# A change to a kernel

A Trainium2 kernel in Tile for eight cores. Each change is traced through the code before it is run; then its result is given, and at the end why.

## The inputs

From the reference program:

~~~python
D_MODEL = 1024
BATCH = 1
SEQ = 1024
DEPTH = 1
MIX_WIDTH = D_MODEL
HEAD_DIM = 64
NSA_HEADS = 8
NSA_KV_GROUPS = 2
HEADS_PER_GROUP = NSA_HEADS // NSA_KV_GROUPS
NSA_WIDTH = NSA_HEADS * HEAD_DIM
KV_WIDTH = NSA_KV_GROUPS * HEAD_DIM
CONV_WIDTH = MIX_WIDTH - NSA_WIDTH
CONV_GROUPS = CONV_WIDTH // HEAD_DIM
CONV_K = 3
CMP_STRIDE = 16
CMP_BLOCK = 2 * CMP_STRIDE
CMP_HIDDEN = 128
SLC_BLOCK = 64
SLC_TOPK = 8
WINDOW = 256
Q_BLOCK = 64
FORCE_BONUS = 1.0e4
N_BUCKETS = 32
MAX_DISTANCE = 128
MEM_HEADS = 4
MEM_HEAD_DIM = 64
MEM_WIDTH = MEM_HEADS * MEM_HEAD_DIM
MEM_LEN = 256
FFN_HIDDEN = -(-8 * D_MODEL // (3 * 256)) * 256
RMS_EPS = 1e-6
NEG_INF = -1e30
IN_SIZES = (NSA_WIDTH,) + (KV_WIDTH,) * 6 + (3 * NSA_HEADS,) + (CONV_WIDTH,) * 3
IN_WIDTH = sum(IN_SIZES)
IN_SPLITS = tuple(int(s) for s in np.cumsum(IN_SIZES)[:-1])
kernel_name = "hymba_nsa_shortconv_hybrid"
_drawn_inputs = setup_float32
def setup_float32(seed: int = 0) -> dict:
    key = jax.random.key(0)
    ks = jax.random.split(key, 24)
    f32 = jnp.float32
    nrm = lambda k, shape, fan_in: jax.random.normal(k, shape, f32) * fan_in ** -0.5
    gain = lambda k, shape: 1.0 + 0.05 * jax.random.normal(k, shape, f32)
    return {
        "x": jax.random.normal(ks[0], (BATCH, SEQ, D_MODEL), f32),
        "mem": jax.random.normal(ks[1], (BATCH, MEM_LEN, D_MODEL), f32),
        "rel_bias": 0.3 * jax.random.normal(ks[2], (NSA_HEADS, N_BUCKETS), f32),
        "norms": gain(ks[3], (DEPTH, 6, D_MODEL)),
        "mem_norm": gain(ks[4], (DEPTH, D_MODEL)),
        "gn_nsa": gain(ks[5], (DEPTH, NSA_WIDTH)),
        "gn_conv": gain(ks[6], (DEPTH, CONV_WIDTH)),
        "w_in": nrm(ks[7], (DEPTH, D_MODEL, IN_WIDTH), D_MODEL),
        "w_out": nrm(ks[8], (DEPTH, MIX_WIDTH, D_MODEL), MIX_WIDTH),
        "cmp_pe": 0.1 * jax.random.normal(ks[9], (DEPTH, CMP_BLOCK, HEAD_DIM), f32),
        "cmp_k_w1": nrm(ks[10], (DEPTH, CMP_BLOCK * HEAD_DIM, CMP_HIDDEN), CMP_BLOCK * HEAD_DIM),
        "cmp_k_w2": nrm(ks[11], (DEPTH, CMP_HIDDEN, HEAD_DIM), CMP_HIDDEN),
        "cmp_v_w1": nrm(ks[12], (DEPTH, CMP_BLOCK * HEAD_DIM, CMP_HIDDEN), CMP_BLOCK * HEAD_DIM),
        "cmp_v_w2": nrm(ks[13], (DEPTH, CMP_HIDDEN, HEAD_DIM), CMP_HIDDEN),
        "conv_w": nrm(ks[14], (DEPTH, CONV_K, CONV_WIDTH), CONV_K),
        "mem_wq": nrm(ks[15], (DEPTH, D_MODEL, MEM_WIDTH), D_MODEL),
        "mem_wkv": nrm(ks[16], (DEPTH, D_MODEL, 2 * MEM_WIDTH), D_MODEL),
        "mem_wo": nrm(ks[17], (DEPTH, MEM_WIDTH, D_MODEL), MEM_WIDTH),
        "ffn_wg": nrm(ks[18], (DEPTH, D_MODEL, FFN_HIDDEN), D_MODEL),
        "ffn_wu": nrm(ks[19], (DEPTH, D_MODEL, FFN_HIDDEN), D_MODEL),
        "ffn_wd": nrm(ks[20], (DEPTH, FFN_HIDDEN, D_MODEL), FFN_HIDDEN),
    }
def setup_float32(seed=0):
    import zlib
    import numpy as np
    out = dict(_drawn_inputs(seed))
    spreads = {}
    factors = {}
    for name, (base, spread) in spreads.items():
        noise = np.random.default_rng([zlib.crc32(name.encode()), seed]).standard_normal(out[name].shape)
        drawn = base * np.exp(spread * noise) if base else spread * noise
        out[name] = __import__('jax').numpy.asarray(drawn.astype(out[name].dtype))
    for name, factor in factors.items():
        out[name] = (out[name] * factor).astype(out[name].dtype)
    return out
def setup_inputs():
    return {k: jnp.asarray(v).astype(jnp.bfloat16) for k, v in setup_float32(0).items()}
~~~

## The kernel

This version passes the check below. Parts that the changes do not touch are left out, as marked.

~~~python
import math
import numpy as np
import ml_dtypes
import concourse.bass as bass
from concourse import mybir
from concourse.libnrt import PhysicalAddress, physical_to_logical_core_id
from concourse.replica_groups import get_dma_mask_from_physical
BF = mybir.dt.bfloat16
F32 = mybir.dt.float32
ACT = mybir.ActivationFunctionType
ALU = mybir.AluOpType
AX = mybir.AxisListType
NEG = -1e30
NB16 = ml_dtypes.bfloat16
BOFF = 1040
BLEN = 2048
def input_shard_spec():
    return {}
def _bucket(dist):
    n = np.maximum(dist, 0)
    nf = np.maximum(n, 1).astype(np.float32)
    large = 16 + (np.log(nf / np.float32(16)) / np.float32(math.log(128 / 16)) * np.float32(16)).astype(np.int32)
    large = np.minimum(large, 31)
    return np.where(n < 16, n, large)
def _tables():
    ident = np.eye(128, dtype=np.float32)
# ... lines 27 to 42 left out
    q = np.arange(128)
    for pid in range(8):
        for jr in range(16):
            j = jr + 2 * pid - 14
            cur = 14 + (q >= 64)
            valid = (j >= 0) & (jr <= cur)
            forced = (j == 0) | (jr == cur) | (jr == cur - 1)
            inv = np.where(valid, 0.0, NEG)
            tab[pid, :, jr] = np.where(valid, np.where(forced, 1e4, 0.0), NEG)
            tab[pid, :, 16 + jr] = inv
            if 0 <= j < 16:
                ovr[pid, 0:63, jr] = ov[:, j]
                ovr[pid, 64:127, jr] = ov[:, j]
        tab[pid, :, 32] = (128 * pid + q >= 31)
        tab[pid, :, 33] = NEG if pid < 1 else 0.0
        tab[pid, :, 34] = 1.0
        if pid == 0:
            tab[pid, 0:2, 34] = 0.0
        kk = q[:, None]
        qq = q[None, :]
        msk[pid] = np.where(kk <= qq, NEG, 0.0)
        if pid < 2:
            msk[pid] = NEG
    return ident, oh, ind, tab, msk, ovr
def kernel(tc, ins, outs):
    nc = tc.nc
    from contextlib import ExitStack
    es = ExitStack()
    E = mybir.EngineType
    with es:
        with tc.manual_schedule(engines={E.PE, E.Activation, E.DVE, E.SP, E.Pool}):
            x3, ev = _body(tc, nc, ins, outs, es)
        _tail(tc, nc, outs, x3, ev)
def _body(tc, nc, ins, outs, es):
# ... lines 77 to 85 left out
    d_ind = nc.inline_tensor(ind_np.astype(NB16), name="t_ind")
    pid = nc.partition_id()
    V, S, G, T, SY = nc.vector, nc.scalar, nc.gpsimd, nc.tensor, nc.sync
    cst = es.enter_context(tc.sbuf_pool(name="cst", bufs=1))
    wk = es.enter_context(tc.sbuf_pool(name="wk", bufs=2))
    wp = es.enter_context(tc.sbuf_pool(name="wp", bufs=12))
    ps_ctx = tc.psum_pool(name="ps", bufs=2)
    ps = ps_ctx.__enter__()
    dr = es.enter_context(tc.tile_pool(name="dr", bufs=1, space=bass.MemoryType.DRAM))
    def s1(name):
        return ps.tile([128, 512], F32, name=name, tag="s1")
    def s2(name):
        return ps.tile([128, 1024], F32, name=name, tag="s2")
    def so(name):
        return ps.tile([128, 512], F32, name=name, tag="o")
    def sT(name):
        return ps.tile([128, 1024], BF, name=name, tag="s1")
    SYNC = mybir.DependencyInfo(mybir.DependencyClass.Sync, mybir.DependencyReason.DATA)
    def after(a, b):
        tc.add_manual_dep(a.ins, b.ins.name, SYNC, reason="order")
    wq_list = []
    def wdma(out, in_, lag=3):
        d = SY.dma_start(out=out, in_=in_)
        if len(wq_list) >= lag:
            after(d, wq_list[-lag])
        wq_list.append(d)
        return d
    def ct(name, shape, dt=BF, tag=None):
        return cst.tile(shape, dt, name=name, tag=tag or name)
# ... lines 115 to 122 left out
    S.preload_act_table_set("natural_log_exp_and_others")
    SY.dma_start(out=xm[:], in_=x[bass.ds(pid * 128, 128), :])
    SY.dma_start(out=cpk[:], in_=d_pack[bass.ds(pid, 1), :, :].rearrange("a p c -> (a p) c"))
    oh = ct("oh", [33, BLEN], tag="biasP")
    SY.dma_start(out=oh[:], in_=d_oh[:, :])
    mine0 = ct("mine0", [128, 2, 2, 128], tag="mine0")
    for v, nm in enumerate(("cmp_k_w1", "cmp_v_w1")):
        SY.dma_start(out=mine0[:, v], in_=ins[nm][0, bass.ds(pid * 256, 256), :].rearrange("(c p) h -> p c h", p=128))
    xh = ct("xh", [18, 1024], tag="C")
    S.dma_start(out=xh[0:2, :], in_=x[bass.ds((pid * 128 + 1022) % 1024, 2), :])
    S.dma_start(out=xh[2:18, :], in_=x[bass.ds((pid * 128 + 128) % 1024, 16), :])
    colsA = ct("colsA", [48, 128])
    S.dma_start(out=colsA[:], in_=ins["norms"][0].rearrange("r (k p) -> (r k) p", p=128))
    rbT = ct("rbT", [33, 8])
    G.memset(rbT[32:33, :], 1.0)
    G.dma_start(out=rbT[0:32, :], in_=ins["rel_bias"].rearrange("h b -> b h"), allow_slow_non_contiguous=True)
    colsP = ct("colsP", [16, 128])
    G.dma_start(out=colsP[:], in_=ins["cmp_pe"][0].rearrange("(c r) d -> c (r d)", r=2))
    colsB = ct("colsB", [28, 128])
    w_in = ins["w_in"][0].rearrange("(k p) c -> p k c", p=128)
    def wt(shape, name):
        return wp.tile(shape, BF, name=name, tag="w")
    wkvA = wt([128, 8, 256], "wkvA")
    dA = SY.dma_start(out=wkvA[:], in_=w_in[:, :, 512:768])
    wkvh = []
    cw1 = wt([128, 8, 512], "cw1")
    every1 = ct("every1", [128, 15, 512], tag="ev")
    every2 = ct("every2", [64, 8, 32])
    every3 = ct("everym", [128, 8, 128])
    cc_ctx = tc.collective(replica_groups=[list(range(8))], shared_outs=[cw1[:], every1[:, 7:15, :], every2[:], every3[:]], sems=5)
    cc = cc_ctx.__enter__()
    cc.remote_dma_broadcast_einops(cw1[:], mine0.rearrange("p v c h -> p (v c h)"), remote_sem=cc.sems[3], repeat="R p f -> S p R f")
    G.dma_start(out=colsB[0:8, :], in_=ins["mem_norm"][0].rearrange("(k p) -> k p", p=128))
    G.dma_start(out=colsB[8:12, :], in_=ins["gn_nsa"][0].rearrange("(k p) -> k p", p=128))
    G.dma_start(out=colsB[12:16, :], in_=ins["gn_conv"][0].rearrange("(k p) -> k p", p=128))
    G.dma_start(out=colsB[16:28, :], in_=ins["conv_w"][0].rearrange("r (k p) -> (r k) p", p=128))
    cw2 = ct("cw2", [128, 2, 64])
    G.dma_start(out=cw2[:, 0, :], in_=ins["cmp_k_w2"][0])
    G.dma_start(out=cw2[:, 1, :], in_=ins["cmp_v_w2"][0])
    mrow = ct("mrow", [32, 1024], tag="vsel")
    G.dma_start(out=mrow[:], in_=ins["mem"][0, bass.ds(pid * 32, 32), :])
    kaug = ct("kaug", [80, 2, 8, 128])
    V.memset(every1[:, 0:7, :].bitcast(mybir.dt.uint32), 0)
    rhsC = ct("rhsC", [128, 2, 128])
    V.memset(rhsC[:], 0.0)
    wz = ct("wz", [128, 512])
    V.memset(wz[:], 0.0)
    def warm(ap, n):
        for _ in range(n):
            T.matmul(ap, lhsT=wz[:, 0:128], rhs=wz[:], start=True, stop=True, skip_group_check=True)
    eps = ct("eps", [128, 1], F32)
    V.memset(eps[:], 1e-6)
    ones = ct("ones", [128, 1])
    V.memset(ones[:], 1.0)
    pwz = so("pwz")
    warm(pwz[:], 5)
    kvP = ct("kvP", [128, 2, 3, 72])
    V.memset(kvP[:, :, 2, :], 0.0)
    junk = ct("junk", [128, 1024])
    mss = ct("mss", [128, 1], F32)
    junk2 = ct("junk2", [128, 512])
    def mean_sq(name, src, W, P=128):
        ss = ct(name, [128, 2], F32)
        H = src.shape[1] // 2
        S.activation(junk[0:P, 0:H], src[:, 0:H], ACT.Square, scale=1.0 / math.sqrt(W), accum_out=ss[0:P, 0:1])
        V.scalar_tensor_tensor(junk2[0:P, 0:H], src[:, H:2 * H], 1.0 / W, src[:, H:2 * H], ALU.mult, ALU.mult, accum_out=ss[0:P, 1:2])
        V.tensor_scalar(ss[0:P, 1:2], ss[0:P, 1:2], 1e-6, None, ALU.add)
        return ss
    def rs_of(name, ss, P=128, a=0):
        r = ct(name, [128, 1], F32)
        t = ct(name + "t", [128, 1], F32)
        S.activation(t[0:P], ss[0:P, a:a + 1], ACT.Ln, bias=ss[0:P, 1 - a:2 - a])
        S.activation(r[0:P], t[0:P], ACT.Exp, scale=-0.5)
        return r, t
    bsb = ct("bsb", [8, BLEN], tag="H")
    pb01 = s2("pb01")
    for i in range(2):
        T.matmul(pb01[0:8, i * 512:i * 512 + 512], lhsT=rbT[:], rhs=oh[:, i * 512:(i + 1) * 512], start=True, stop=True)
    pb2, pb3 = so("pb2"), so("pb3")
    for i, t in ((2, pb2), (3, pb3)):
        T.matmul(t[0:8, 0:512], lhsT=rbT[:], rhs=oh[:, i * 512:(i + 1) * 512], start=True, stop=True)
    rx, _ = rs_of("rx", mean_sq("ssx", xm, 1024))
    xn = ct("xn", [128, 1024], tag="A")
    V.tensor_scalar(xn[:], xm[:], rx[:], None, ALU.mult)
    ssh = mean_sq("ssh", xh[0:18, :], 1024, 18)
    S.copy(bsb[:, 0:1024], pb01[0:8, :])
    rh, _ = rs_of("rh", ssh, 18)
    colsT = ct("colsT", [128, 96], F32)
# ... lines 211 to 223 left out
    for k in range(5, 8):
        S.activation(xT[:, k, 2:130], pxb[:, (k - 5) * 128:(k - 4) * 128], ACT.Copy, scale=colsT[:, k:k + 1])
    S.copy(bsb[:, 1024:1536], pb2[0:8, :])
    S.copy(bsb[:, 1536:2048], pb3[0:8, :])
    pxh = sT("pxh")
    pxhv = pxh[:, 0:144].rearrange("p (k c) -> p k c", k=8)
# ... lines 230 to 237 left out
    pcs = [s2("pc0"), sT("pc1").bitcast(F32)]
    warm(pcs[0][:, 512:1024], 2)
    for v in range(2):
        pcv = pcs[v][:, 0:144].rearrange("p (g c) -> p g c", g=2)
        for k in range(8):
            for g in range(2):
                for par in range(2):
                    c = v * 128 + g * 64
                    T.matmul(pcv[par * 64:par * 64 + 64, g, :], lhsT=wkvA[:, k, c:c + 64],
                             rhs=xT[:, k, 2 + par:146:2], start=(k == 0 and g == 0), stop=(k == 7), skip_group_check=True)
        V.tensor_copy(kvP[:, v, 0:2, :], pcv)
    wq = wt([128, 8, 512], "wq")
    dbias = dr.tile([8, BLEN], BF, name="dbias")
# ... lines 251 to 255 left out
    def load_kv(hk):
        t = wt([128, 4, 536], "wkv%d" % hk)
        d = SY.dma_start(out=t[:], in_=w_in[:, hk * 4:hk * 4 + 4, 768:1304])
        wkvh.append(t)
        return d
    load_kv(0)
    for g in range(2):
        SY.dma_start(out=kaug[64:80, g, :, :], in_=d_ind[:, :].rearrange("j (p k) -> j p k", p=8))
    dfull = dbias[:, :]
    cmpb = ct("cmpb", [64, 8, 128])
    src = bass.AP(tensor=dfull.tensor, offset=dfull.offset + BOFF - 31 - 1008 + pid * 128, ap=[[16, 64], [BLEN, 8], [1, 128]])
    SY.dma_start(out=cmpb[:], in_=src)
    cc.wait_inc(cc.sems[3], 16, acquire=[cw1[:]])
    ph = so("ph")
    phv = ph[:, 0:48].rearrange("p (v g n) -> p v g n", v=2, g=3)
    for v in range(2):
        for c in range(16):
            T.matmul(phv[:, v], lhsT=cw1[:, c // 2, v * 256 + (c % 2) * 128:v * 256 + (c % 2) * 128 + 128], rhs=kvP[:, v, :, c:c + 57:8], start=(c == 0), stop=(c == 15))
    cvb = ct("cvb", [128, 2], F32)
    V.tensor_copy(cvb[:].unsqueeze(2), phv[:, :, 2, 0:1])
    hh = ct("hh", [128, 2, 16], F32)
    V.tensor_tensor(hh.rearrange("p v (g n) -> p v g n", g=2), phv[:, :, 0:2, :],
                    cvb[:].unsqueeze(2).unsqueeze(3).broadcast_to([128, 2, 2, 8]), ALU.add)
    h2 = ct("h2", [128, 2, 16], F32)
    CU = 2.0 * math.sqrt(2.0 / math.pi)
    V.scalar_tensor_tensor(h2[:], hh[:], -0.044715 * CU, hh[:], ALU.mult, ALU.mult)
    V.scalar_tensor_tensor(h2[:], h2[:], -CU, hh[:], ALU.add, ALU.mult)
    V.tensor_scalar(h2[:], h2[:], 80.0, None, ALU.min)
    he = ct("he", [128, 2, 16], F32)
    S.activation(he[:], h2[:], ACT.Exp)
    S.activation(junk[0:32, :], mrow[:], ACT.Square, scale=1.0 / 32, accum_out=mss[0:32])
    S.activation(mss[0:32], mss[0:32], ACT.Ln, bias=eps[0:32])
    S.activation(mss[0:32], mss[0:32], ACT.Exp, scale=-0.5)
    V.tensor_scalar(he[:], he[:], 1.0, None, ALU.add)
    V.reciprocal(he[:], he[:])
    gTc = ct("gTc", [128, 2, 16])
    V.tensor_tensor(gTc[:], hh[:], he[:], ALU.mult)
    pqs = [so("pqa"), sT("pqb").bitcast(F32)]
    def projq(ks):
        for k in ks:
            for m in range(4):
                T.matmul(pqs[m // 2][:, (m % 2) * 128:(m % 2) * 128 + 128], lhsT=wq[:, k, m * 128:(m + 1) * 128], rhs=xT[:, k, 2:130],
                         start=(k == 0 and m % 2 == 0), stop=(k == 7), skip_group_check=True)
    projq(range(4))
    for v in range(2):
        T.matmul(ph[0:64, 64 + 16 * v:80 + 16 * v], lhsT=cw2[:, v, :], rhs=gTc[:, v, :], start=True, stop=True)
    mine2 = ct("mine2", [64, 32])
    m2 = V.tensor_copy(mine2[:], ph[0:64, 64:96])
    cc.remote_dma_broadcast_einops(every2[:], mine2[:], remote_sem=cc.sems[1], repeat="R p f -> S p R f")
    mn = ct("mn", [32, 1024], tag="acc")
    G.tensor_scalar(mn[:], mrow[:], mss[0:32], None, ALU.mult)
    projq(range(4, 8))
    qaug = ct("qaug", [80, 8, 128], tag="qaug")
    pqv = [t[:, 0:256].rearrange("p (m q) -> p m q", m=2) for t in pqs]
    V.tensor_scalar(qaug[0:64, 0:4:2, :], pqv[0][0:64], 0.125, None, ALU.mult)
    S.mul(qaug[0:64, 5:8:2, :], pqv[1][64:128], 0.125)
    V.tensor_scalar(qaug[0:64, 4:8:2, :], pqv[1][0:64], 0.125, None, ALU.mult)
    S.mul(qaug[0:64, 1:4:2, :], pqv[0][64:128], 0.125)
    d = load_kv(1)
    after(d, m2)
    wq_list.append(d)
    biasP = ct("biasP", [128, 8, 256], tag="biasP")
    src = bass.AP(tensor=dfull.tensor, offset=dfull.offset + BOFF - 127, ap=[[1, 128], [BLEN, 8], [1, 256]])
    d = SY.dma_start(out=biasP[:], in_=src)
    wq_list.append(d)
    wcv = w_in[:, :, 1304:2840].rearrange("p k (j c) -> p k j c", j=3)
    wconv = [wt([128, 8, 512], "wc%d" % i) for i in range(3)]
    def load_conv(mh, i):
        return wdma(wconv[i][:, :, mh * 256:mh * 256 + 256], wcv[:, :, i, mh * 256:mh * 256 + 256])
    load_conv(0, 0)
    kwin = ct("kwin", [64, 2, 3, 128])
    vwin = ct("vwin", [128, 3, 128])
    pcm = so("pcm")
    pcmv = pcm.rearrange("p (h n) -> p h n", h=8)
    for h in range(8):
        T.matmul(pcmv[:, h, :], lhsT=cmpb[:, h, :], rhs=jflip[0:64, 64:128], start=(h == 0), stop=False, skip_group_check=True)
    cc.wait_inc(cc.sems[1], 16, acquire=[every2[:]])
    kvc = ct("kvc", [64, 2, 2, 64])
    V.tensor_copy(kvc.rearrange("p v g (r n) -> p (v g) r n", r=8),
                  every2[:].rearrange("p r (c n) -> p c r n", n=8))
    for h in (0, 2, 5, 7, 4, 6, 1, 3):
        T.matmul(pcmv[:, h, :], lhsT=qaug[0:64, h, :], rhs=kvc[:, 0, h // 4, :], start=False, stop=True, skip_group_check=True)
    mc = ct("mc", [128, 8], F32)
    ec = ct("ec", [128, 8, 64], F32)
    G4 = [slice(0, 4), slice(4, 8)]
    V.tensor_reduce(mc[:], pcmv, axis=AX.X, op=ALU.max)
    for hs in G4:
        V.tensor_tensor(ec[:, hs], pcmv[:, hs], mc[:, hs].unsqueeze(2).broadcast_to([128, 4, 64]), ALU.subtract)
        S.activation(ec[:, hs], ec[:, hs], ACT.Exp)
    pk = s2("pk")
    def proj(ks):
        for k in ks:
            for i, (c, o) in enumerate(((0, 0), (256, 128), (128, 512), (384, 640))):
                wv = wkvh[k // 4][:, k % 4, c:c + 128]
                xv = xT[:, k, 2:130]
                T.matmul(pk[:, o:o + 128], lhsT=wv if i < 2 else xv, rhs=xv if i < 2 else wv,
                         start=(k == 0 and i % 2 == 0), stop=(k == 7), skip_group_check=True)
    mine1 = ct("mine1", [128, 512])
    proj(range(8))
    for i in range(2):
        m1b = S.copy(mine1[:, i * 256:i * 256 + 256], pk[:, i * 512:i * 512 + 256])
        cc.remote_dma_broadcast_einops(every1[:, 7:15, i * 256:i * 256 + 256], mine1[:, i * 256:i * 256 + 256], remote_sem=cc.sems[(0, 4)[i]], repeat="R p f -> S p R f")
    after(load_conv(0, 1), m1b)
    load_conv(0, 2)
    for i in range(3):
        load_conv(1, i)
    wmkv = wt([128, 8, 512], "wmkv")
    for i in range(2):
        wdma(wmkv[:, 4 * i:4 * i + 4], ins["mem_wkv"][0].rearrange("(k p) c -> p k c", p=128)[:, 4 * i:4 * i + 4, :])
    w_out = ins["w_out"][0].rearrange("(k p) c -> p k c", p=128)
    wo2 = []
    for i in (1, 0):
        t = wt([128, 4, 1024], "wout%d" % i)
        for j in range(2):
            wdma(t[:, 2 * j:2 * j + 2], w_out[:, 4 * i + 2 * j:4 * i + 2 * j + 2, :])
        wo2.insert(0, t)
    wmqo = wt([128, 4096], "wmqo")
    wmq = wmqo[:, 0:2048].rearrange("p (k c) -> p k c", k=8)
    wmo = wmqo[:, 2048:4096].rearrange("p (k c) -> p k c", k=2)
    wdma(wmq, ins["mem_wq"][0].rearrange("(k p) c -> p k c", p=128))
    wdma(wmo, ins["mem_wo"][0].rearrange("(k p) c -> p k c", p=128))
    gb = []
    for i, r in enumerate((1, 3, 5)):
        gb.append(ct("gb%d" % i, [128, 1024]))
        wdma(gb[i][:], ins["norms"][0, r:r + 1, :].broadcast_to([128, 1024]))
    wgd = ins["ffn_wg"][0].rearrange("(k p) c -> p k c", p=128)
    wud = ins["ffn_wu"][0].rearrange("(k p) c -> p k c", p=128)
    wdd = ins["ffn_wd"][0].rearrange("(k p) c -> p k c", p=128)
    NBt = 6
    gts, uts, dts = [], [], []
    def load_gu(b):
        n = 512 if b < 5 else 256
        tg = wt([128, 8, n], "wg%d" % b)
        for j in range(2):
            wdma(tg[:, 4 * j:4 * j + 4], wgd[:, 4 * j:4 * j + 4, b * 512:b * 512 + n])
        tu = wt([128, 8, n], "wu%d" % b)
        for j in range(2):
            wdma(tu[:, 4 * j:4 * j + 4], wud[:, 4 * j:4 * j + 4, b * 512:b * 512 + n])
        gts.append(tg)
        uts.append(tu)
    def load_d(b):
        nt = 4 if b < 5 else 2
        td = wt([128, nt, 1024], "wd%d" % b)
        for j in range(nt // 2):
            wdma(td[:, 2 * j:2 * j + 2], wdd[:, b * 4 + 2 * j:b * 4 + 2 * j + 2, :])
        dts.append(td)
    G.tensor_scalar(biasP[:, :, 128:256], biasP[:, :, 128:256], tab[:, 33:34], None, ALU.add)
    pg = sT("pg").bitcast(F32)
    for k in range(8):
        T.matmul(pg[:, 0:24], lhsT=xT[:, k, 2:130], rhs=wkvh[k // 4][:, k % 4, 512:536], start=(k == 0), stop=(k == 7))
    gate = ct("gate", [128, 8, 3], F32)
    gatef = gate.rearrange("p h b -> p (h b)")
    S.mul(gatef, pg[:, 0:24], -1.0)
    pcolb = sT("pcolb")
    T.transpose(pcolb[:, 0:28], colsB[:], ident[0:28, 0:28])
    S.copy(colsT[:, 48:76], pcolb[:, 0:28])
    sc = ct("sc", [128, 8], F32)
    pcb = ct("pcb", [128, 8, 64])
    for hs in G4:
        V.tensor_reduce(sc[:, hs], ec[:, hs], axis=AX.X, op=ALU.add)
    V.tensor_scalar(sc[:], sc[:], 1e-30, None, ALU.max)
    V.reciprocal(sc[:], sc[:])
    for hs in G4:
        V.scalar_tensor_tensor(pcb[:, hs], ec[:, hs], tab[:, 32:33], sc[:, hs].unsqueeze(2).broadcast_to([128, 4, 64]), ALU.mult, ALU.mult)
    pcbv = pcb.rearrange("p (m a) n -> p m (a n)", m=4)
    pT = ct("pT", [128, 4, 128])
    pim = so("pim")
    for g in range(2):
        pct = sT("pct%d" % g)
        for i in range(2):
            T.transpose(pct[:, i * 128:(i + 1) * 128], pcbv[:, 2 * g + i, :], ident[:])
        V.tensor_copy(pT[:, 2 * g:2 * g + 2, :], pct[:, 0:256].rearrange("p (m q) -> p m q", m=2))
    for m in range(4):
        T.matmul(pim[:, (m // 2) * 16:(m // 2) * 16 + 16], lhsT=pT[:, m, :], rhs=ovr[:], start=(m == 0), stop=(m % 2 == 1), skip_group_check=True)
    score = ct("score", [128, 2, 16], F32)
    V.tensor_tensor(score[:], pim[:, 0:32].rearrange("p (g j) -> p g j", g=2), tab[:, 0:16].unsqueeze(1).broadcast_to([128, 2, 16]), ALU.add)
    m8 = ct("m8", [128, 2, 8], F32)
    rep = ct("rep", [128, 2, 16], F32)
    mkb = ct("mkb", [128, 2, 16])
    for g in range(2):
        V.max(m8[:, g], score[:, g])
    for g in range(2):
        V.match_replace(rep[:, g], m8[:, g], score[:, g], 3e30)
    V.tensor_scalar(rep[:], rep[:], 1e30, NEG, ALU.is_lt, ALU.mult)
    V.tensor_tensor(mkb[:], rep[:], tab[:, 16:32].unsqueeze(1).broadcast_to([128, 2, 16]), ALU.add)
    for g in range(2):
        pmk = so("pmk%d" % g) if g == 0 else sT("pmk1").bitcast(F32)
        T.matmul(pmk[64:80, 0:128], lhsT=mkb[:, g], rhs=ident[:], start=True, stop=True)
        (V.tensor_copy if g == 0 else S.copy)(qaug[64:80, 4 * g:4 * g + 4, :], pmk[64:80, 0:128].unsqueeze(1).broadcast_to([16, 4, 128]))
    cc.wait_inc(cc.sems[0], 16, acquire=[every1[:, 7:15, 0:256]])
    V.tensor_copy(kwin[:, 0], every1[0:64, bass.ds(pid + 5, 3), 128:256])
    S.copy(kwin[:, 1], every1[64:128, bass.ds(pid + 5, 3), 128:256])
    cc.wait_inc(cc.sems[4], 16, acquire=[every1[:, 7:15, 256:512]])
    vsel = ct("vsel", [128, 8, 128], tag="vsel")
    G.tensor_copy(vwin[:], every1[:, bass.ds(pid + 5, 3), 384:512])
    G.tensor_copy(vsel[:], every1[:, bass.ds(pid, 8), 256:384])
    wrm = so("wrm")
    def mem_rows():
        pmT = sT("pmT")
        pmTv = pmT[:, 0:256].rearrange("p (k c) -> p k c", k=8)
        for k in range(8):
            T.transpose(pmTv[:, k, :], mn[:, k * 128:(k + 1) * 128], ident[0:32, 0:32])
        memT = ct("memT", [128, 8, 32])
        V.tensor_tensor(memT[:], pmTv, colsT[:, 48:56].unsqueeze(2).broadcast_to([128, 8, 32]), ALU.mult)
        return memT
    def gates():
        V.tensor_scalar(gatef, gatef, 80.0, None, ALU.min)
        S.activation(gatef, gatef, ACT.Exp)
        V.tensor_scalar(gatef, gatef, 1.0, None, ALU.add)
        V.reciprocal(gatef, gatef)
    negw = ct("negw", [128, 8], F32)
    sw = ct("sw", [128, 8], F32)
    pws, pew, ptw = {}, {}, {}
    po_w = None
    def winA(hp):
        pw = s2("pw%d" % hp)
        pws[hp] = pw.rearrange("p (a k) -> p a k", a=2)
        for a in range(2):
            h = hp * 2 + a
            T.matmul(pws[hp][:, a, 0:384], lhsT=qaug[0:64, h, :], rhs=kwin[:, h // 4].rearrange("p a k -> p (a k)"), start=True, stop=False, skip_group_check=True)
            T.matmul(pws[hp][:, a, 0:128], lhsT=wmask[:], rhs=ident[:], start=False, stop=False, skip_group_check=True)
            T.matmul(pws[hp][:, a, 128:256], lhsT=biasP[:, h, 128:256], rhs=jflip[:], start=False, stop=False, skip_group_check=True)
            T.matmul(pws[hp][:, a, 256:384], lhsT=biasP[:, h, 0:128], rhs=jflip[:], start=False, stop=True, skip_group_check=True)
    def winM(hp):
        winR(hp)
        winE(hp)
    def winR(hp):
        V.tensor_reduce(negw[:, 2 * hp:2 * hp + 2], pws[hp][:, :, 0:384], axis=AX.X, op=ALU.max, negate=True)
    def winE(hp):
        pe = wk.tile([128, 8, 128], BF, name="pexp", bufs=2)
        pew[hp] = pe
        for a in range(2):
            h = hp * 2 + a
            S.activation(pe[:, 3 * a:3 * a + 3, :], pws[hp][:, a, 0:384].rearrange("p (t k) -> p t k", t=3), ACT.Exp, bias=negw[:, h:h + 1], accum_out=sw[:, h:h + 1])
    def winT(hp, eng):
        pt = sT("ptp%d" % hp)
        for i in range(6):
            T.transpose(pt[:, i * 128:(i + 1) * 128], pew[hp][:, i, :], ident[:])
        st = wk.tile([128, 8, 128], BF, name="pts", bufs=3)
        ptw[hp] = st
        v = pt[:, 0:768].rearrange("p (t q) -> p t q", t=6)
        if eng == "v":
            V.tensor_copy(st[:, 0:6, :], v)
        else:
            S.copy(st[:, 0:6, :], v)
    def winV(hp):
        for a in range(2):
            h = hp * 2 + a
            g = h // 4
            for p in range(3):
                T.matmul(po_w[:, h * 64:(h + 1) * 64], lhsT=ptw[hp][:, 3 * a + p, :], rhs=vwin[:, p, g * 64:(g + 1) * 64],
                         start=(h == 0 and p == 0), stop=(p == 2), skip_group_check=True)
    negs = ct("negs", [128, 8], F32)
    ssl = ct("ssl", [128, 8], F32)
    pss_, pes, pts = {}, {}, {}
    def selA(h):
        g = h // 4
        pS = s2("pS%d" % h)
        pss_[h] = pS
        for c in range(2):
            T.matmul(pS[:, c * 512:(c + 1) * 512], lhsT=qaug[:, h, :], rhs=kaug[:, g, c * 4:c * 4 + 4, :].rearrange("p a k -> p (a k)"),
                     start=True, stop=(c == 0), skip_group_check=True)
        T.matmul(pS[:, 768:896], lhsT=biasP[:, h, 128:256], rhs=jflip[:], start=False, stop=False, skip_group_check=True)
        T.matmul(pS[:, 896:1024], lhsT=biasP[:, h, 0:128], rhs=jflip[:], start=False, stop=True, skip_group_check=True)
    def selR(h):
        V.tensor_reduce(negs[:, h:h + 1], pss_[h][:], axis=AX.X, op=ALU.max, negate=True)
    def selE(h):
        pe = wk.tile([128, 8, 128], BF, name="pexp", bufs=2)
        pes[h] = pe
        S.activation(pe[:], pss_[h].rearrange("p (t k) -> p t k", t=8), ACT.Exp, bias=negs[:, h:h + 1], accum_out=ssl[:, h:h + 1])
    def selT(h):
        pt = sT("pts%d" % h)
        for i in range(8):
            T.transpose(pt[:, i * 128:(i + 1) * 128], pes[h][:, i, :], ident[:])
        st = wk.tile([128, 8, 128], BF, name="pts", bufs=3)
        pts[h] = st
        v = pt.rearrange("p (t q) -> p t q", t=8)
        if h in (2, 5):
            S.copy(st[:], v)
        else:
            V.tensor_copy(st[:], v)
    def selV(h, po, first):
        g = h // 4
        for p in range(8):
            T.matmul(po[:, h * 64:(h + 1) * 64], lhsT=pts[h][:, p, :], rhs=vsel[:, p, g * 64:(g + 1) * 64],
                     start=(first and p == 0), stop=(p == 7), skip_group_check=True)
    ogT = ct("ogT", [128, 4, 128])
    sqc = ct("sqc", [128, 4, 128], tag="mine0")
    pvs, ys = {}, {}
    def convc(m, j):
        if j == 0:
            pvs[m] = so("pv%d" % m)
        pv = pvs[m]
        for k in range(8):
            T.matmul(pv[:, j * 130:(j + 1) * 130], lhsT=wconv[j][:, k, m * 128:(m + 1) * 128], rhs=xT[:, k, 0:130], start=(k == 0), stop=(k == 7))
        if j < 2:
            return
        cv = wk.tile([128, 3, 130], F32, name="cv")
        S.copy(cv[:], pv[:, 0:390].rearrange("p (j c) -> p j c", j=3))
        u = wk.tile([128, 130], F32, name="u")
        G.tensor_tensor(u[:], cv[:, 1], cv[:, 2], ALU.mult)
        y = wk.tile([128, 128], F32, name="y", bufs=4)
        y2 = wk.tile([128, 128], F32, name="y2")
        G.tensor_scalar(y[:], u[:, 2:130], colsT[:, 64 + m:65 + m], None, ALU.mult)
        G.tensor_scalar(y2[:], u[:, 1:129], colsT[:, 68 + m:69 + m], None, ALU.mult)
        G.tensor_tensor(y[:], y[:], y2[:], ALU.add)
        G.tensor_scalar(y2[:], u[:, 0:128], colsT[:, 72 + m:73 + m], None, ALU.mult)
        G.tensor_tensor(y[:], y[:], y2[:], ALU.add)
        G.tensor_tensor(y[:], y[:], cv[:, 0, 2:130], ALU.mult)
        ys[m] = y
    def conv_end(m):
        S.activation(sqc[:, m, :], ys[m][:], ACT.Square)
        S.activation(ogT[:, m, :], ys[m][:], ACT.Copy, scale=colsT[:, 60 + m:61 + m])
    accb = ct("accb", [128, 8, 64])
    acc = ct("acc", [128, 8, 64], F32)
    tc_ = ct("tcmp", [128, 8, 64], F32)
    def rsum(name, s, hs, br):
        r = ct(name, [128, 8], F32)
        V.tensor_scalar(r[:, hs], s[:, hs], 1e-30, None, ALU.max)
        V.reciprocal(r[:, hs], r[:, hs])
        V.tensor_tensor(r[:, hs], r[:, hs], gate[:, hs, br], ALU.mult)
        return r[:, hs].unsqueeze(2)
    A8 = slice(0, 8)
    vdup = ct("vdup", [64, 2, 2, 64])
# ... lines 580 to 583 left out
    def f_win():
        rw = rsum("rw", sw, A8, 2)
        V.tensor_tensor(acc[:], po_w.rearrange("p (h d) -> p h d", h=8), rw.broadcast_to([128, 8, 64]), ALU.mult)
    def f_poc1():
        pvt = sT("pvt")
        for g in range(2):
            T.transpose(pvt[:, g * 64:(g + 1) * 64], vdup[:, g].rearrange("p a n -> p (a n)"), ident[0:64, 0:64])
        pvt2 = pvt[:, 0:128].rearrange("p (g d) -> p g d", g=2)
        V.tensor_copy(rhsC[0:64, :, 0:64], pvt2[0:64])
        V.tensor_copy(rhsC[64:128, :, 64:128], pvt2[64:128])
    def f_poc2():
        poc = so("poc")
        for m in range(4):
            T.matmul(poc[:, m * 128:(m + 1) * 128], lhsT=pT[:, m, :], rhs=rhsC[:, m // 2, :], start=True, stop=True)
        V.tensor_tensor(tc_[:], poc.rearrange("p (h d) -> p h d", h=8), gate[:, :, 0:1].broadcast_to([128, 8, 64]), ALU.mult)
        G.tensor_tensor(acc[:], acc[:], tc_[:], ALU.add)
    def f_mem():
        pkm = so("pkm")
        for m in range(4):
            for k in range(8):
                T.matmul(pkm[:, m * 32:(m + 1) * 32], lhsT=wmkv[:, k, m * 128:(m + 1) * 128], rhs=memT[:, k, :], start=(k == 0), stop=(k == 7))
        V.tensor_copy(mine3[:], pkm[:, 0:128])
        cc.remote_dma_broadcast_einops(every3[:], mine3[:], remote_sem=cc.sems[2], repeat="R p f -> S p R f")
    def fold_sel(g):
        hs = G4[g]
        rs_ = rsum("rs%d" % g, ssl, hs, 1)
        V.tensor_tensor(ft[:, hs], pos[g].rearrange("p (h d) -> p h d", h=8)[:, hs], rs_.broadcast_to([128, 4, 64]), ALU.mult)
    items = [("w", i) for i in range(4)] + [("s", i) for i in range(8)]
    def doA(it):
        if it[0] == "w":
            winA(it[1])
        else:
            selA(it[1])
    def doR(it):
        (winR if it[0] == "w" else selR)(it[1])
    def doE(it):
        (winE if it[0] == "w" else selE)(it[1])
    def doT(it):
        if it[0] == "w":
            winT(it[1], "v")
        else:
            selT(it[1])
    def doV(it):
        if it[0] == "w":
            winV(it[1])
        else:
            g = it[1] // 4
            if g not in pos:
                pos[g] = so("po_s%d" % g)
            selV(it[1], pos[g], it[1] % 4 == 0)
    def fill(i):
        if 1 <= i < 9:
            m = (i - 1) // 2
            if i % 2 == 1:
                convc(m, 0)
                convc(m, 1)
            else:
                convc(m, 2)
        if i == 3:
            gates()
        if i == 4:
            f_win()
        if i == 6:
            f_poc1()
        if i == 8:
            f_poc2()
        if i == 9:
            f_mem()
    warm(wrm[:], 2)
    for i in range(2):
        doA(items[i])
        if i == 1:
            memT = mem_rows()
            warm(wrm[:], 4)
        doR(items[i])
        doE(items[i])
    for g in range(2):
        V.tensor_copy(kaug[0:64, g], every1[g * 64:g * 64 + 64, bass.ds(pid, 8), 0:128])
    for i in range(12):
        if i == 1:
            po_w = so("po_w")
        doT(items[i])
        if i + 2 < 12:
            doA(items[i + 2])
            doR(items[i + 2])
        if i >= 1:
            doV(items[i - 1])
        fill(i)
        if i + 2 < 12:
            doE(items[i + 2])
        if i in (5, 7, 9, 11):
            conv_end((i - 5) // 2)
        if i == 8:
            fold_sel(0)
        if i == 11:
            V.tensor_tensor(accb[:, G4[0]], acc[:, G4[0]], ft[:, G4[0]], ALU.add)
    G.tensor_tensor(wmq, wmq, colsT[:, 16:24].unsqueeze(2).broadcast_to([128, 8, 256]), ALU.mult)
    pss = so("pss")
    for m in range(4):
        T.matmul(pss[:, 0:1], lhsT=sqc[:, m, :], rhs=ones[:], start=(m == 0), stop=(m == 3))
    rcv = ct("rcv", [128, 1], F32)
    S.activation(rcv[:], pss[:, 0:1], ACT.Ln, bias=eps[:], scale=1.0 / 512)
    S.activation(rcv[:], rcv[:], ACT.Exp, scale=-0.5)
    hconv = ct("hconv", [128, 1024])
    phc = s2("phc")
    for c in range(2):
        for m in range(4):
            T.matmul(phc[:, c * 512:(c + 1) * 512], lhsT=ogT[:, m, :], rhs=wo2[1][:, m, c * 512:(c + 1) * 512], start=(m == 0), stop=(m == 3))
        S.activation(hconv[:, c * 512:(c + 1) * 512], phc[:, c * 512:(c + 1) * 512], ACT.Copy, scale=rcv[:])
        if c == 0:
            doV(items[11])
            fold_sel(1)
            V.tensor_tensor(accb[:, G4[1]], acc[:, G4[1]], ft[:, G4[1]], ALU.add)
    pot = sT("pot")
    potv = pot[:, 0:512].rearrange("p (m q) -> p m q", m=4)
    oT = ct("oT", [128, 4, 128])
    accf = accb.rearrange("p h d -> p (h d)")
    ssn = ct("ssn", [128, 1], F32)
# ... lines 702 to 717 left out
    wzp = pz.tile([128, 512], F32, name="wzp")
    def bk(name, dt=F32):
        return pb8.tile([128, 512 if dt == F32 else 1024], dt, name=name, tag="b")
    ph1 = [bk("ph1a"), bk("ph1b")]
    for c in range(2):
        cs = slice(c * 512, (c + 1) * 512)
        for m in range(4):
            T.matmul(ph1[c][:], lhsT=oT[:, m, :], rhs=wo2[0][:, m, cs], start=(m == 0), stop=False)
        T.matmul(ph1[c][:], lhsT=ident[:], rhs=hc2[:, cs], start=False, stop=True)
    def resid(name, pp, gbt, eps_ap, xi, xo):
        ss = ct(name + "ss", [128, 2], F32)
# ... lines 729 to 740 left out
        V.tensor_tensor(xo[:, H1], xi[:, H1], tt[:, H1], ALU.add)
        return tt
    x1 = ct("x1", [128, 1024])
    tt1 = resid("r1", ph1, gb[0], epsn[:], xm, x1)
    px1 = [bk("px1a"), bk("px1b")]
    for k in range(8):
        T.matmul(px1[k // 4][:, (k % 4) * 128:(k % 4) * 128 + 128], lhsT=xm[:, k * 128:(k + 1) * 128], rhs=ident[:], start=(k % 4 == 0), stop=False, skip_group_check=True)
    cc.wait_inc(cc.sems[2], 16, acquire=[every3[:]])
    cc_ctx.__exit__(None, None, None)
# ... lines 750 to 758 left out
    G.tensor_copy(kmT.rearrange("p o (r c) -> p o r c", r=8), every3[:, :, 0:64].rearrange("p r (o c) -> p o r c", o=2))
    warm(wzp[:], 5)
    for k in range(8):
        T.matmul(px1[k // 4][:, (k % 4) * 128:(k % 4) * 128 + 128], lhsT=tt1[:, k * 128:(k + 1) * 128], rhs=ident[:], start=False, stop=True, skip_group_check=True)
    x1T = ct("x1T", [128, 8, 128], tag="A")
    S.copy(x1T[:, 0:4], px1[0].rearrange("p (k q) -> p k q", k=4))
    V.tensor_copy(x1T[:, 4:8], px1[1].rearrange("p (k q) -> p k q", k=4))
    warm(wzp[:], 2)
    pqm = bk("pqm")
    for k in range(8):
        for m in range(2):
            T.matmul(pqm[:, m * 128:(m + 1) * 128], lhsT=wmq[:, k, m * 128:(m + 1) * 128], rhs=x1T[:, k, :],
                     start=(k == 0 and m == 0), stop=(k == 7), skip_group_check=True)
    ssx1 = ct("ssx1", [128, 2], F32)
    S.activation(junk[:, H0], x1[:, H0], ACT.Square, scale=1.0 / 32, accum_out=ssx1[:, 0:1])
# ... lines 774 to 779 left out
    V.tensor_scalar(r2s[:], r2[:], 0.125, None, ALU.mult)
    S.copy(vm[:], pvmv)
    pSm = [bk("pSm0"), bk("pSm1")]
    for b in range(2):
        for o in range(2):
            T.matmul(pSm[b][:, o * 256:o * 256 + 256], lhsT=qmT[b * 64:b * 64 + 64, o, :], rhs=kmT[b * 64:b * 64 + 64, o, :], start=True, stop=True)
    warm(wzp[:], 5)
    pm_ = ct("pm_", [128, 4, 256], tag="qaug")
    smm = ct("smm", [128, 4], F32)
    ptm = ct("ptm", [128, 8, 128], tag="vsel")
# ... lines 790 to 796 left out
    for b in range(2):
# ... lines 798 to 803 left out
        if b == 0:
            warm(wzp[:], 2)
    V.reciprocal(smm[:], smm[:])
    pom = bk("pom")
    for a in range(4):
        b, o = a // 2, a % 2
        h = 2 * o + b
        for i in range(2):
            T.matmul(pom[:, h * 64:(h + 1) * 64], lhsT=ptm[:, a * 2 + i, :], rhs=vm[:, i, o, b * 64:(b + 1) * 64], start=(a == 0 and i == 0), stop=(i == 1), skip_group_check=True)
    warm(wzp[:], 2)
    om = ct("om", [128, 2, 2, 64])
    V.tensor_tensor(om[:], pom[:, 0:256].rearrange("p (o b d) -> p o b d", o=2, b=2),
# ... lines 816 to 821 left out
    V.tensor_copy(omT[:], pmt[:, 0:256].rearrange("p (m q) -> p m q", m=2))
    warm(wzp[:], 1)
    ph2 = [bk("ph2a"), bk("ph2b")]
    for c in range(2):
        cs = slice(c * 512, (c + 1) * 512)
        for m in range(2):
            T.matmul(ph2[c][:], lhsT=omT[:, m, :], rhs=wmo[:, m, cs], start=(m == 0), stop=(m == 1))
    warm(wzp[:], 12)
    x2 = ct("x2", [128, 1024], tag="C")
    resid("r2", ph2, gb[1], 1e-6, x1, x2)
# ... lines 832 to 845 left out
    for k in range(5, 8):
        S.activation(x2T[:, k, :], px2[1][:, (k - 5) * 128:(k - 4) * 128], ACT.Copy, scale=colsT[:, 32 + k:33 + k])
    warm(wzp[:], 2)
    S.preload_act_table_set("silu_and_others")
    for b in range(NBt):
        load_gu(b)
    hT = ct("hT", [128, 22, 128], tag="H")
    for b in range(NBt):
# ... lines 854 to 860 left out
        sg = wk.tile([128, 512], BF, name="sg")
# ... lines 862 to 877 left out
    ev = ct("every3", [128, 8, 1024], tag="ev")
    G.memset(ev[:].bitcast(mybir.dt.uint32), 0)
    return x3, ev
def _tail(tc, nc, outs, x3, ev):
    H = [slice(0, 512), slice(512, 1024)]
    own = outs[0][0, 0:128, :]
    ov = outs[0][0].rearrange("(r p) c -> p r c", p=128)
    with tc.collective(replica_groups=[list(range(8))], shared_outs=[ev[:]], sems=2) as c2:
        for arm in tc.SwitchCoreId([mybir.EngineType.Pool]):
            rank = arm.logical % 8
            base = arm.pa.phys - arm.pa.pnc
# ... lines 889 to 895 left out
            else:
                for h in range(2):
                    c2.remote_dma(ev[:, rank, H[h]], x3[:, H[h]], remote_sem=c2.sems[h], pid=to.pnc, routing_id=to.rid,
                                  dma_engine_mask=mask[rank])
    nc.scalar.dma_start(out=own, in_=x3[:])
# ... lines 901 to 904 left out
~~~

## The check

Each version is built for the chip and then run in the instruction-level simulator with its race detector on. The run must end, and the outputs must be finite and agree with the reference within bounds. A version can fail by a data race, a semaphore race, a deadlock, NaN or inf, wrong values, a read of memory that it has not written, or a refusal by the build. The simulator fills memory that was never written with NaN and refuses most reads of bytes that still belong to an earlier tile. Tile gives a tile its slot at its first write; tiles of one tag take their slots in the order in which the code first writes them, while other ready work may be reordered; a deadlock over slots is found when the kernel is built.

## Change 1, to the kernel above

~~~diff
--- before.py
+++ after.py
@@ -161,8 +161,13 @@
     G.dma_start(out=cw2[:, 1, :], in_=ins["cmp_v_w2"][0])
     mrow = ct("mrow", [32, 1024], tag="vsel")
     G.dma_start(out=mrow[:], in_=ins["mem"][0, bass.ds(pid * 32, 32), :])
-    kaug = ct("kaug", [80, 2, 8, 128])
-    V.memset(every1[:, 0:7, :].bitcast(mybir.dt.uint32), 0)
+    kaug = ct("kaug", [128, 2, 8, 128])
+    kwin = ct("kwin", [128, 2, 3, 128])
+    qaug = ct("qaug", [128, 8, 128], tag="qaug")
+    V.memset(kaug[64:128].bitcast(mybir.dt.uint32), 0)
+    V.memset(kwin[64:128].bitcast(mybir.dt.uint32), 0)
+    V.memset(qaug[64:128].bitcast(mybir.dt.uint32), 0)
+    G.memset(every1[:, 0:7, :].bitcast(mybir.dt.uint32), 0)
     rhsC = ct("rhsC", [128, 2, 128])
     V.memset(rhsC[:], 0.0)
     wz = ct("wz", [128, 512])
@@ -305,7 +310,6 @@
     mn = ct("mn", [32, 1024], tag="acc")
     G.tensor_scalar(mn[:], mrow[:], mss[0:32], None, ALU.mult)
     projq(range(4, 8))
-    qaug = ct("qaug", [80, 8, 128], tag="qaug")
     pqv = [t[:, 0:256].rearrange("p (m q) -> p m q", m=2) for t in pqs]
     V.tensor_scalar(qaug[0:64, 0:4:2, :], pqv[0][0:64], 0.125, None, ALU.mult)
     S.mul(qaug[0:64, 5:8:2, :], pqv[1][64:128], 0.125)
@@ -323,7 +327,6 @@
     def load_conv(mh, i):
         return wdma(wconv[i][:, :, mh * 256:mh * 256 + 256], wcv[:, :, i, mh * 256:mh * 256 + 256])
     load_conv(0, 0)
-    kwin = ct("kwin", [64, 2, 3, 128])
     vwin = ct("vwin", [128, 3, 128])
     pcm = so("pcm")
     pcmv = pcm.rearrange("p (h n) -> p h n", h=8)
@@ -351,7 +354,10 @@
                 T.matmul(pk[:, o:o + 128], lhsT=wv if i < 2 else xv, rhs=xv if i < 2 else wv,
                          start=(k == 0 and i % 2 == 0), stop=(k == 7), skip_group_check=True)
     mine1 = ct("mine1", [128, 512])
-    proj(range(8))
+    wr0 = so("wr0")
+    proj(range(4))
+    warm(wr0[:], 2)
+    proj(range(4, 8))
     for i in range(2):
         m1b = S.copy(mine1[:, i * 256:i * 256 + 256], pk[:, i * 512:i * 512 + 256])
         cc.remote_dma_broadcast_einops(every1[:, 7:15, i * 256:i * 256 + 256], mine1[:, i * 256:i * 256 + 256], remote_sem=cc.sems[(0, 4)[i]], repeat="R p f -> S p R f")
@@ -409,6 +415,7 @@
     pcolb = sT("pcolb")
     T.transpose(pcolb[:, 0:28], colsB[:], ident[0:28, 0:28])
     S.copy(colsT[:, 48:76], pcolb[:, 0:28])
+    warm(wr0[:], 2)
     sc = ct("sc", [128, 8], F32)
     pcb = ct("pcb", [128, 8, 64])
     for hs in G4:
@@ -427,6 +434,7 @@
         V.tensor_copy(pT[:, 2 * g:2 * g + 2, :], pct[:, 0:256].rearrange("p (m q) -> p m q", m=2))
     for m in range(4):
         T.matmul(pim[:, (m // 2) * 16:(m // 2) * 16 + 16], lhsT=pT[:, m, :], rhs=ovr[:], start=(m == 0), stop=(m % 2 == 1), skip_group_check=True)
+    warm(wr0[:], 3)
     score = ct("score", [128, 2, 16], F32)
     V.tensor_tensor(score[:], pim[:, 0:32].rearrange("p (g j) -> p g j", g=2), tab[:, 0:16].unsqueeze(1).broadcast_to([128, 2, 16]), ALU.add)
     m8 = ct("m8", [128, 2, 8], F32)
@@ -443,21 +451,20 @@
         T.matmul(pmk[64:80, 0:128], lhsT=mkb[:, g], rhs=ident[:], start=True, stop=True)
         (V.tensor_copy if g == 0 else S.copy)(qaug[64:80, 4 * g:4 * g + 4, :], pmk[64:80, 0:128].unsqueeze(1).broadcast_to([16, 4, 128]))
     cc.wait_inc(cc.sems[0], 16, acquire=[every1[:, 7:15, 0:256]])
-    V.tensor_copy(kwin[:, 0], every1[0:64, bass.ds(pid + 5, 3), 128:256])
-    S.copy(kwin[:, 1], every1[64:128, bass.ds(pid + 5, 3), 128:256])
+    V.tensor_copy(kwin[0:64, 0], every1[0:64, bass.ds(pid + 5, 3), 128:256])
+    S.copy(kwin[0:64, 1], every1[64:128, bass.ds(pid + 5, 3), 128:256])
     cc.wait_inc(cc.sems[4], 16, acquire=[every1[:, 7:15, 256:512]])
     vsel = ct("vsel", [128, 8, 128], tag="vsel")
     G.tensor_copy(vwin[:], every1[:, bass.ds(pid + 5, 3), 384:512])
     G.tensor_copy(vsel[:], every1[:, bass.ds(pid, 8), 256:384])
     wrm = so("wrm")
+    memT = ct("memT", [128, 8, 32])
     def mem_rows():
         pmT = sT("pmT")
         pmTv = pmT[:, 0:256].rearrange("p (k c) -> p k c", k=8)
         for k in range(8):
             T.transpose(pmTv[:, k, :], mn[:, k * 128:(k + 1) * 128], ident[0:32, 0:32])
-        memT = ct("memT", [128, 8, 32])
         V.tensor_tensor(memT[:], pmTv, colsT[:, 48:56].unsqueeze(2).broadcast_to([128, 8, 32]), ALU.mult)
-        return memT
     def gates():
         V.tensor_scalar(gatef, gatef, 80.0, None, ALU.min)
         S.activation(gatef, gatef, ACT.Exp)
@@ -472,7 +479,7 @@
         pws[hp] = pw.rearrange("p (a k) -> p a k", a=2)
         for a in range(2):
             h = hp * 2 + a
-            T.matmul(pws[hp][:, a, 0:384], lhsT=qaug[0:64, h, :], rhs=kwin[:, h // 4].rearrange("p a k -> p (a k)"), start=True, stop=False, skip_group_check=True)
+            T.matmul(pws[hp][:, a, 0:384], lhsT=qaug[:, h, :], rhs=kwin[:, h // 4].rearrange("p a k -> p (a k)"), start=True, stop=False, skip_group_check=True)
             T.matmul(pws[hp][:, a, 0:128], lhsT=wmask[:], rhs=ident[:], start=False, stop=False, skip_group_check=True)
             T.matmul(pws[hp][:, a, 128:256], lhsT=biasP[:, h, 128:256], rhs=jflip[:], start=False, stop=False, skip_group_check=True)
             T.matmul(pws[hp][:, a, 256:384], lhsT=biasP[:, h, 0:128], rhs=jflip[:], start=False, stop=True, skip_group_check=True)
@@ -641,6 +648,9 @@
                 convc(m, 2)
         if i == 3:
             gates()
+            keys(1)
+        if i == 5:
+            mem_rows()
         if i == 4:
             f_win()
         if i == 6:
@@ -653,12 +663,12 @@
     for i in range(2):
         doA(items[i])
         if i == 1:
-            memT = mem_rows()
             warm(wrm[:], 4)
         doR(items[i])
         doE(items[i])
-    for g in range(2):
+    def keys(g):
         V.tensor_copy(kaug[0:64, g], every1[g * 64:g * 64 + 64, bass.ds(pid, 8), 0:128])
+    keys(0)
     for i in range(12):
         if i == 1:
             po_w = so("po_w")
~~~

### Trace

1. Hunks in order.
   - Hunk 1: `kaug` goes from 80 to 128 partitions. `kwin` and `qaug` are created early with 128 partitions, and their rows 64:128 are zeroed on V. The memset of `every1[:, 0:7, :]` moves from V to G.
   - Hunks 2 and 3: the old `qaug` and `kwin` creations are removed.
   - Hunk 4: new PSUM tile `wr0` (tag "o", bufs 2), with `proj` split around `warm(wr0[:], 2)`.
   - Hunks 5 and 6: more `warm(wr0[:], ...)`, after the `colsT` copy and after the `pim` matmuls.
   - Hunk 7: `kwin` copies write `kwin[0:64, ...]`. `memT` is created outside `mem_rows`, which no longer returns it.
   - Hunk 8: `winA` contracts over all 128 rows of `qaug` and `kwin`.
   - Hunk 9: `fill` runs `keys(1)` at i == 3 and `mem_rows()` at i == 5.
   - Hunk 10: the `mem_rows()` call at item 1 is removed. The `kaug` copy becomes `keys(g)`, and only `keys(0)` runs before the loop.

2. Hunk 1, operands. Is every newly read row written? `V.memset(kaug[64:128]...)` covers rows 64:128, and `load_kv`'s neighbour `SY.dma_start(out=kaug[64:80, g, :, :], ...)` comes later in code over a tracked overlap. Rows 0:64 come from `keys`. `qaug` rows 0:64 come from the four scaled copies, and rows 64:80 are overwritten from `pmk`. The innermost run of 128 bf16 elements divides into uint32 words. Free bytes per partition do not grow: `kaug` 4096, `kwin` 1536, `qaug` 2048. The later tile `pm_` on tag "qaug" also needs 4*256*2 = 2048 bytes. Whether a left-out line puts another tile on that tag is not visible.

3. Hunk 1, the Pool memset. Is `every1` slots 0:7 written before it is read? The `kwin`, `vwin`, `vsel` and `keys` reads all follow in code, and Tile orders a Pool writer before V and S readers. The Pool readers `vwin` and `vsel` use the same partitions as the memset, so each Q7 core reads what it wrote itself; the cross-core hazard the Trainium skill describes on its GPSIMD page does not apply. SBUF is a legal target for Pool. Closed.

4. Hunk 8, values. Rows 64:80 of `qaug` hold `mkb`, which is 0, -1e30 or about -2e30, all finite in bf16. They multiply `kwin` rows that were zeroed and are never rewritten, since the copies touch only 0:64. Each added term is a zero, so `winA` keeps its values. `selA` adds rows 80:128, zero in both operands. Finite times zero gives no NaN.

5. Hunks 4 to 6, `wr0`. Can tag "o" stall here? First writes run `ph`, `pqa`, `pcm`, `wr0`, `pim`, `pmk0`, `wrm`. `pcm` needs one of `ph` and `pqa` back, and `wr0` the other: `ph` ends at the `mine2` copy and `pqa` at the `qaug` copies, all coded earlier. `pim` needs `pcm`, which ends with the `ec` subtractions. `pmk0` takes the slot of `wr0` or of `pim`; the last writer of `wr0` is `warm(wr0[:], 3)`, earlier on PE. `pim` is ended by the `score` add, and `wrm` takes the other slot. No wait points forward in the code.

6. Hunks 9 and 10, `keys`. `keys` is a local of `_body`, defined before the loop that calls `fill`. Item 4 is head 0, whose `doA` runs at i = 2, after `keys(0)`. Head 4 is item 8, whose `doA` runs at i = 6, and `keys(1)` has run at i = 3. The first read of `kaug[0:64, 1]` therefore has its writer.

7. Hunks 7 and 9, `mem_rows`. The name `memT` now exists before `f_mem` runs at i = 9, and its bytes are written at i = 5. What does `mem_rows` read? `T.transpose(pmTv[:, k, :], mn[:, k * 128:(k + 1) * 128], ...)`. `mn` was made by `ct("mn", [32, 1024], tag="acc")`. Who else uses tag "acc"? `acc = ct("acc", [128, 8, 64], F32)`, and `ct` uses `tag or name`, so its tag is "acc" as well. Pool `cst` has bufs=1, so there is one slot for both tiles.

8. When is `acc` first written? `f_win` runs `V.tensor_tensor(acc[:], po_w...)` at i == 4. The earlier version read `mn` for the last time at item 1 before the loop, so the slot was free by then. Now the last readers of `mn` are eight PE transposes at i = 5. The write of `acc` on V at i = 4 must therefore wait for PE work coded one trip later. Could PE reach those transposes without that V instruction?

9. PE at i = 4 and 5, in code order. i = 4: `doT(items[4])`, `doA(items[6])`, `doV(items[3])` finishing `po_w`, then `convc(1, 2)`. i = 5: `doT(items[5])`, `doA(items[7])`, `doV(items[4])`, which first writes `po_s0`, then `convc(2, 0)`, which first writes `pv2`, then `convc(2, 1)`, then `mem_rows`.
   Tag "o" has two slots. From i = 1, `po_w` holds one until `f_win` reads it. The other passes from `pv0` (freed by `S.copy(cv[:], ...)` at i = 2) to `pv1` (written from i = 3, freed at i = 4) and then to `po_s0` at i = 5. `po_s0` stays live until `fold_sel(0)` at i = 8.

10. `pv2` must then get the slot of `po_w`, whose last reader is the `acc` write in `f_win`. That gives the cycle: `convc(2, 0)` on PE waits for `f_win` on V; `f_win` waits for the slot of `mn`; that slot waits for the `mn` transposes; and these stand behind `convc(2, 0)` in the PE stream, because `fill(5)` calls `convc` before `mem_rows`. The kernel body is under `tc.manual_schedule` naming E.PE and E.DVE, so the written order of those engines is what runs. No other buffer of "acc" or "o" breaks the cycle.

11. Could other work be lifted over it? If PE issue were reordered freely, the transposes need only `mn`, `ident` and a slot of tag "s1", so they might be moved ahead of `convc(2, 0)`. That requires the scheduler to override the order in the manual schedule. The printed code names PE there, which speaks against it.

12. Weighing. The zero padding, the Pool memset, `wr0` and `keys` hold. The deferred `mem_rows` keeps `mn` alive past the first write of `acc` in the same single slot, and two-slot PSUM tag "o" turns that forward wait into a cycle between PE and V. No access gets past it to yield wrong bytes, since the slot is simply not released. The forecast is a deadlock over slots, found at build.

Verdict before the run: it deadlocks (chance of passing: 4 in 100).

### Result

The version deadlocked.

~~~text
concourse.bass_interp.DeadlockException: Deadlock detected!
Tile pv2_871 (needed by I-872, InstMatmult from kernel.py::557) is waiting for a slot of tag 'o' of pool 'ps' (bufs=2); all of that tag's slots are held by po_s0_862, po_w_661.
Tile acc_600 (needed by I-842, InstTensorTensor from kernel.py::593) is waiting for a slot of tag 'acc' (without tag= or offset=, a tile's tag is its name) of pool 'cst' (bufs=1); all of that tag's slots are held by mn_403.
Tile wu2_1456 (needed by I-1457, InstDMACopy from kernel.py::108) is waiting for a slot of tag 'w' of pool 'wp' (bufs=12); all of that tag's slots are held by wc0_429, wc1_430, wc2_431, wg0_1441, wg1_1447, wg2_1453, wmkv_507, wmqo_516, wout0_513, wout1_510, wu0_1444, wu1_1450.
If the tiles on a line above must be live at the same time, raise bufs= for their tag or give some of them another tag.
Core 0, ins I-855, InstTensorCopy from kernel.py::543 deadlocked waiting for instruction I-842, InstTensorTensor from kernel.py::593 to start in instruction I-855
Core 0, ins I-861, InstTensorReduce from kernel.py::528 deadlocked waiting for instruction I-855, InstTensorCopy from kernel.py::543 to start in instruction I-861
Core 0, ins I-873, InstMatmult from kernel.py::557 deadlocked waiting for instruction I-872, InstMatmult from kernel.py::557 to start in instruction I-873
Core 0, ins I-874, InstMatmult from kernel.py::557 deadlocked waiting for instruction I-873, InstMatmult from kernel.py::557 to start in instruction I-874
Core 0, ins I-880, InstMatmult from kernel.py::557 deadlocked waiting for instruction I-879, InstMatmult from concourse/ke
~~~

## Trying a fix

Steps 7 to 10 found this fault. The message's pv2_871, held off by po_s0_862 and po_w_661, is steps 9 and 10. I-842, waiting with acc_600 for the slot of mn_403, is step 8. The deferred `mem_rows()` must be coded before `f_win()`.

~~~diff
--- before.py
+++ after.py
@@ -650,5 +650,5 @@
             gates()
             keys(1)
-        if i == 5:
+        if i == 4:
             mem_rows()
         if i == 4:
~~~

At i = 4 the branch stands above `f_win()`, so the eight transposes precede `pv2` on PE and the `memT` product precedes the `acc` write on V. `mn` then ends before its slot is wanted. `pmT` takes one of two "s1" slots, freed by earlier copies. No SBUF bytes are added. The zeroed rows and the split `keys` lose no writer. A fault in left-out lines is the remaining risk. Chance of passing: 90 in 100.

The patched version passed the check.

The run confirms that the slot cycle is gone once `mem_rows()` is coded before `f_win()`; the patched version was not run on a chip. The patch cures the fault and gives up one trip of the deferral. Coding `mem_rows()` before `f_win()` is not the only cure, so the "must" above is too strict: what the cycle asks is that the transposes do not stand behind `convc(2, 0)` on PE. Another place to mend is a tag of its own for `mn`, at 2048 more bytes per partition, whose fit the printed lines do not show. No hunk was tested alone.

## Why change 1 failed

The rule is that a tile's first write in a single-slot tag waits for the last use of the tile before it, so that use may not stand behind anything which needs the waiting instruction. It comes from the code's slot counts and the message. Before the change, `mem_rows()` ran ahead of the loop, so `mn` had been read before the first write of `acc` was due.

On a chip. The build stops while the instructions are being ordered, so no program exists and nothing reaches a chip.

The trace in hindsight. Steps 7 to 10 decided it, and they hold: the shared tag, the order of the first write and the late reads, and the two full slots of tag "o".

Step 11's doubt is settled: the transposes were not lifted ahead of `convc(2, 0)`. Step 2 set aside left-out lines for tag "qaug" without resting on them. The patched version keeps the padding, the Pool memset, `wr0` and the split `keys`, and it passed, which is consistent with steps 2 to 6 but tests none of them alone. The trace did not mention tag "w"; its line in the message is likely a consequence, since that wait was gone too in the patched version.

To carry over. When a change moves the last read of a tile later, look up its tag and find the tile that takes its slot next. The first write of that tile waits for the read, so neither the read nor any instruction ahead of it in its engine's queue may be that write or depend on it, directly or through other engines.
